# A change to a kernel

A Trainium2 kernel in Tile. Each change is traced through the code before it is run; then its result is given, and at the end why.

## The inputs

From the reference program:

~~~python
D_MODEL = 1024
BATCH = 1
SEQ = 256
DEPTH = 2
D_FF = 2816
DEEPNORM_ALPHA = (2.0 * DEPTH) ** 0.25
DEEPNORM_BETA = (8.0 * DEPTH) ** -0.25
LN_EPS = 1e-5
RMS_EPS = 1e-6
CONV_K = 4
GDN_QK_HEADS = 4
GDN_V_HEADS = 8
GDN_DK = 128
GDN_DV = 128
GDN_CHUNK = 64
GDN_QK_W = GDN_QK_HEADS * GDN_DK
GDN_V_W = GDN_V_HEADS * GDN_DV
GDN_CONV_DIM = 2 * GDN_QK_W + GDN_V_W
SSD_D_INNER = D_MODEL
SSD_HEADDIM = 64
SSD_HEADS = SSD_D_INNER // SSD_HEADDIM
SSD_GROUPS = 2
SSD_STATE = 128
SSD_CHUNK = 128
SSD_CONV_DIM = SSD_D_INNER + 2 * SSD_GROUPS * SSD_STATE
HYB_IN = GDN_CONV_DIM + GDN_V_W + 2 * GDN_V_HEADS + SSD_D_INNER + SSD_CONV_DIM + SSD_HEADS
HYB_OUT = GDN_V_W + SSD_D_INNER
NSA_HEADS = 16
NSA_GROUPS = 2
NSA_DK = 64
NSA_DV = 64
ROPE_DIM = NSA_DK // 4
ROPE_THETA = 500000.0
CMP_LEN = 32
CMP_STRIDE = 16
CMP_HIDDEN = 256
SEL_LEN = 64
SEL_TOPK = 8
SEL_LOCAL = 2
FORCE_SCORE = 1e4
WINDOW = 512
Q_BLOCK = 128
kernel_name = 'hybrid_gdn_ssd_nsa_macaron_deepnorm'
~~~

The reference program's inputs, by name, type and shape:

~~~text
x: float32 [1, 256, 1024]
positions: int32 [1, 256]
ln_g: float32 [2, 3, 1024]
ln_b: float32 [2, 3, 1024]
ffn_w_in: float32 [2, 2, 1024, 5632]
ffn_w_out: float32 [2, 2, 2816, 1024]
hyb_w_in: float32 [1, 1024, 5664]
gdn_conv_w: float32 [1, 4, 2048]
gdn_a_log: float32 [1, 8]
gdn_dt_bias: float32 [1, 8]
gdn_norm_w: float32 [1, 128]
ssd_conv_w: float32 [1, 4, 1536]
ssd_conv_b: float32 [1, 1536]
ssd_a_log: float32 [1, 16]
ssd_dt_bias: float32 [1, 16]
ssd_d: float32 [1, 16]
ssd_norm_w: float32 [1, 1024]
hyb_w_out: float32 [1, 2048, 1024]
nsa_w_in: float32 [1, 1024, 1840]
nsa_cmp_pos: float32 [1, 2, 32, 64]
nsa_cmp_w1: float32 [1, 2, 2048, 256]
nsa_cmp_w2: float32 [1, 2, 256, 64]
nsa_w_out: float32 [1, 1024, 1024]
~~~

## The kernel

This version passes the check below. Parts that the changes do not touch are left out, as marked.

~~~python
import math
from contextlib import ExitStack
import numpy as np
import concourse.bass as bass
import concourse.tile as tile
from concourse import mybir
F32 = mybir.dt.float32
F32R = mybir.dt.float32r
I32 = mybir.dt.int32
AF = mybir.ActivationFunctionType
OP = mybir.AluOpType
AX = mybir.AxisListType.X
AX2 = mybir.AxisListType.XY
PSUM = bass.MemoryType.PSUM
P = 128
T = 256
D = 1024
KD = D // P
DFF = 2816
ALPHA = (2.0 * 2) ** 0.25
LN_EPS = 1e-5
RAW, M4 = 4, 36
CAPS = {
    "raw": (RAW, "SB"), "m4": (M4, "SB"), "x": (2, "SB"),
    "cv": (3, "SB"),
    "dr": (1, bass.MemoryType.DRAM),
    "ps": (2, bass.MemoryType.PSUM), "mp": (2, bass.MemoryType.PSUM), "acc": (4, bass.MemoryType.PSUM),
}
QUOTAS = {"M": None, "S": (8, 8), "Z": (4, 4), "L": (4, 4), "G": (4, 4), "P": (5, 5), "Q": (5, 5), "D": (4, 4), "W": (12, 24), "R": (8, 8)}
KEPT = ("L", "G")
SHARE = {"tensor": 1.0}
NSA_SB = (("acc",), ("acc", "ps"), ("ps",), ("ps",))
FIRST_BASE, FIRST_STEP, FIRST_X = 36, (2, 2), 1024
CATCH = 1
W_HYB, W_NSA = (60.0, 140.0, 25.0, 40.0, 15.0), (50.0, 60.0, 80.0, 10.0)
KEEP_WARM = 5500
PATTERN = ["RRRSRSRR", "RSRRSRR", "RSRRSRR", "RSRRSRR"]
def H3(t, h):
    return t.rearrange("p (h t) -> p h t", h=h)
DEBUG = None
TRACE = None
class Tl:
    def __init__(self, tag, shape, dtype, name, stream, quota, space):
        self.tag, self.shape, self.dtype, self.name = tag, list(shape), dtype, name
        self.stream, self.quota, self.space = stream, quota, space
        self.real = None
        self.acc = []
        self.left = 0
        self.end = 0.0
        self.order = None
        self.slot_free = None
        self.readers = {}
    def view(self):
        n = 1
        for s in self.shape[1:]:
            n *= s
        return V(self, (), 0, self.shape[0], np.arange(n, dtype=np.int32).reshape(self.shape[1:]), self.dtype)
class V:
    def __init__(self, t, chain, p0, p1, ids, dtype):
        self.t, self.chain, self.p0, self.p1, self.ids, self.dtype = t, chain, p0, p1, ids, dtype
    @property
    def shape(self):
        return [self.p1 - self.p0] + list(self.ids.shape)
    def _new(self, step, ids, p0=None, p1=None, dtype=None):
        return V(self.t, self.chain + (step,), self.p0 if p0 is None else p0, self.p1 if p1 is None else p1, ids,
                 dtype or self.dtype)
    def __getitem__(self, key):
        k = key if isinstance(key, tuple) else (key,)
        a, b, st = k[0].indices(self.p1 - self.p0)
        assert st == 1
        return self._new(("get", key), self.ids[k[1:]], self.p0 + a, self.p0 + b)
    def rearrange(self, pat, **sizes):
        def toks(s):
            out, cur = [], None
            for w in s.replace("(", " ( ").replace(")", " ) ").split():
                if w == "(":
                    cur = []
                elif w == ")":
                    out.append(cur)
                    cur = None
                elif cur is None:
                    out.append([w])
                else:
                    cur.append(w)
            return out
        left, right = (toks(s) for s in pat.split("->"))
        assert left[0] == right[0] and len(left[0]) == 1
        dims = {}
        for grp, n in zip(left[1:], self.ids.shape, strict=True):
            known = 1
            free = None
            for w in grp:
                if w in sizes:
                    dims[w] = sizes[w]
                    known *= sizes[w]
                else:
                    assert free is None
                    free = w
            if free is not None:
                dims[free] = n // known
        names = [w for g in left[1:] for w in g]
        x = self.ids.reshape([dims[w] for w in names])
        x = x.transpose([names.index(w) for g in right[1:] for w in g])
        shape = []
        for g in right[1:]:
            n = 1
            for w in g:
                n *= dims[w]
            shape.append(n)
        return self._new(("re", pat, sizes), x.reshape(shape))
    def to_broadcast(self, shape):
        return self._new(("bc", list(shape)), np.broadcast_to(self.ids, shape[1:]))
    def spread(self, n):
        v = self._new(("all", n), self.ids)
        v.n = n
        return v
    def bitcast(self, dt):
        return self._new(("bit", dt), self.ids, dtype=dt)
# ... lines 119 to 135 left out
class Plan:
    SEM = 150.0
    LAT = {"tensor": dict(tensor=0.0, vector=197.0, scalar=197.0, gpsimd=224.0, sync=250.0),
# ... lines 139 to 141 left out
    LATE = 84.0
    SWITCH = 1300.0
    def __init__(self):
        self.ops = []
        self.tiles = []
        self.base = 0
        self.gate = None
        for e in ("tensor", "vector", "scalar", "gpsimd", "sync"):
            setattr(self, e, _Eng(self, e))
    def tile(self, tag, shape, dtype, name, stream="", quota=None, space="SB"):
        t = Tl(tag, shape, dtype, name, stream, quota, space)
        self.tiles.append(t)
        return t.view()
# ... lines 155 to 203 left out
    def price(self, op, eng, fn, args, kw):
        def n(a):
            return a.ids.size
        ps = lambda a: isinstance(a, V) and a.t.space == bass.MemoryType.PSUM
        if eng == "tensor":
# ... lines 209 to 211 left out
            N, M = r.ids.size, l.ids.size
# ... lines 213 to 221 left out
        N = n(args[0]) if isinstance(args[0], V) else n(args[1])
        if isinstance(args[1] if len(args) > 1 else None, V):
            N = max(N, n(args[1]))
# ... lines 225 to 250 left out
    def latency(self, op, eng, to):
        late = eng == "tensor" and not op.quad and op.args[1].dtype != F32R and op.args[2].ids.size <= P
        return self.LAT[eng][to] + (self.LATE if late and to != "tensor" else 0.0)
    @staticmethod
    def quadrant(op):
        l, r = op.args[1:3]
        return l.p1 - l.p0 <= 64 or (op.fn != "transpose" and l.dtype != F32R and l.ids.size <= 64)
    @staticmethod
    def port(eng, fn, args):
        if eng == "gpsimd":
            return fn in ("tensor_tensor", "tensor_copy") and args[-1] is not OP.pow
        if eng != "vector":
            return False
        sb = [isinstance(a, V) and a.t.space == "SB" for a in args]
        if fn == "tensor_tensor":
            return sb[1] and sb[2]
        if fn == "scalar_tensor_tensor":
            return sb[1] and sb[3]
        return fn in ("tensor_copy", "tensor_scalar") and sb[0] and sb[1]
    TURN = 150.0
    TABLES = {"Exp": "exp", "Silu": "silu", "Sin": "silu"}
# ... lines 272 to 312 left out
        def pending_before(tag, stream, idx):
            for k, q in queues.items():
                if k[0] == tag and k[1] != stream and k[1] not in KEPT and heads[k] < len(q) and q[heads[k]].order < idx:
                    return True
            return False
        def release_ready(op):
            for e in [op.eng] + [a[0] for a in (op.alts or [])]:
                ready[e].append(op)
# ... lines 321 to 346 left out
        def try_tag(tag):
            n = -1
            while n != len(granted):
                n = len(granted)
                for k in queues:
                    if k[0] == tag:
                        try_alloc(k)
        def deps_done(op):
            for t in list(op.alloc or []):
                if t.slot_free is not None:
                    op.alloc.remove(t)
                    op.ready = max(op.ready, t.slot_free)
            if op.alloc:
                for t in op.alloc:
                    blocked[(t.tag, t.stream)].setdefault(id(t), []).append(op)
                for tag in {t.tag for t in op.alloc}:
                    try_tag(tag)
            else:
                release_ready(op)
# ... lines 366 to 434 left out
                    if l.dtype == F32R and run:
                        c += 28.0 if run > 1 else 13.0
                    run = 0
                tick = int(st / 3413.3)
                if tick < 4 and activity.get(tick - 1, 0) < 3060:
                    c *= 2
                cols = r.ids.size * (1 if fn == "matmul" and l.dtype == F32R else 4) * (l.p1 - l.p0) / 128
                activity[tick] = activity.get(tick, 0) + cols
                recent.append((st, cols))
                if len(recent) > 400:
                    del recent[:200]
            if e == "scalar" and op.table:
                table = op.table
            if self.port(eng, fn, args):
                port = st + c
            op.start = st
            if fn == "dma_start":
                dma_free = max(dma_free, st + 1300) + op.nbytes / 360.0
                op.end = dma_free + 600
                free[e] = st + c
            else:
                op.end = st + c
                free[e] = st + c
            order.append((eng, fn, args, kw))
            op.fn, op.eng = fn, eng
            left -= 1
            for s in op.succ:
                lat = 400.0 if fn == "dma_start" else self.latency(op, eng, s.eng)
                s.ready = max(s.ready, op.end + lat)
                s.ndep -= 1
                if s.ndep == 0:
                    deps_done(s)
            for t in op.banks:
                t.readers[eng] = op.end
            for t in op.tiles:
                t.left -= 1
                t.end = max(t.end, op.end + self.SEM)
                if t.left == 0:
                    free_slots[t.tag].append(t.end)
                    live[(t.tag, t.stream)] -= 1
                    try_tag(t.tag)
        self.span = max(op.end for op in ops)
        return order
    table_pen = 400
    turn_pen = 1000000
    def emit(self, tc, pools, order):
        nc = tc.nc
        count = 0
        with tc.manual_schedule():
            for eng, fn, args, kw in order:
                def res(a):
                    nonlocal count
                    if not isinstance(a, V):
                        return a
                    t = a.t
                    if t.real is None:
                        pool, bufs = pools[t.tag]
                        count += 1
                        t.real = pool.tile(t.shape, t.dtype, name=f"{t.name}_{count}", tag=t.tag)
                    return a.real()
                r = getattr(getattr(nc, eng), fn)(*[res(a) for a in args], **{k: res(a) for k, a in kw.items()})
                if DEBUG is not None:
                    DEBUG(r, eng, fn, args)
class _Eng:
    def __init__(self, plan, name):
        self._plan, self._name = plan, name
    def __getattr__(self, fn):
        return lambda *args, **kw: self._plan.add(self._name, fn, args, kw)
class _Gate:
    def __init__(self, plan, idx):
        self.plan, self.idx = plan, idx
    def __enter__(self):
        self.plan.gate = self.idx
    def __exit__(self, *a):
        self.plan.gate = None
class K:
    NT = 2
    LAG = 5
    HOME = ("raw", "raw")
    RSTREAM = "R"
    BY_DMA = ("T1", "T2", "T3", "T4")
    def __init__(self, plan, ins, caps):
        self.nc = self.plan = plan
        self.i = ins
        self.caps = caps
        self.consts()
    def one(self, shape, name, dtype=F32, bufs=1):
        tag = "c_" + name
        self.caps.setdefault(tag, (bufs, "SB"))
        return self.plan.tile(tag, shape, dtype, name, stream="")
    def sm(self, shape, name, bufs=1, dtype=F32):
        n = 1
        for s in shape[1:]:
            n *= s
        if self.arena is None or self.arena[1] + n > 1024:
            self.arena = [self.m4(1024, "arena"), 0]
        t, o = self.arena
        self.arena[1] += n
        v = t[:shape[0], o:o + n]
        if dtype != F32:
            v = v.bitcast(dtype)
        if len(shape) > 2:
            names = "abcdef"[:len(shape) - 1]
            v = v.rearrange(f"p ({' '.join(names)}) -> p {' '.join(names)}", **dict(zip(names, shape[1:])))
        return v
    def m4(self, n, name, stream="M", dtype=F32):
        quota = QUOTAS[stream]
        return self.plan.tile("m4", [P, 1024], dtype, name, stream=stream, quota=quota)[:, :n]
    def pair(self, name):
        t = self.plan.tile("cv", [P, 2 * T], F32, name)
        return t[:, :T], t[:, T:]
    def bank(self, tag):
        return self.plan.tile(tag, [P, 512], F32, tag, space=bass.MemoryType.PSUM)
    def consts(self):
        nc = self.nc
        self.ones = self.one([P, P], "ones")
        nc.gpsimd.memset(self.ones, 1.0)
        def sel(name, op, cm, cj):
            m = self.one([P, P], name)
            nc.gpsimd.affine_select(m, self.ones, pattern=[[cj, P]], compare_op=op, fill=0.0, base=0,
                                    channel_multiplier=cm)
            return m
        self.zeros = self.one([P, P], "zeros")
        nc.gpsimd.memset(self.zeros, 0.0)
        self.ident = sel("ident", OP.is_equal, 1, -1)
        self.m_le = sel("m_le", OP.is_ge, -1, 1)
        self.m_lt = sel("m_lt", OP.is_gt, -1, 1)
        self.m_gt = sel("m_gt", OP.is_gt, 1, -1)
        self.mhalf = self.one([P, 1], "mhalf")
        nc.vector.memset(self.mhalf, -0.5)
    def copy(self, out, in_):
        self.plan.add("scalar", "activation", (out, in_, AF.Copy), {}, alts=[("vector", "tensor_copy", (out, in_), {})])
    def zero(self, t):
        n = int(t.ids.size) // P
        if len(t.shape) == 3:
            t = t.rearrange("p a b -> p (a b)")
        self.nc.sync.dma_start(H3(t, n), self.zeros[:, None, :].to_broadcast([P, n, P]))
    def split(self, hi, lo, src):
        self.copy(hi, src)
        self.nc.vector.tensor_tensor(lo, src, hi.bitcast(F32), OP.subtract)
    def unit(self, srcs, parts):
        raw = self.plan.tile("raw", [P, 2048], F32, "raw", stream="W")
        for dst, src in srcs:
            self.nc.sync.dma_start(dst(raw), src)
        out = []
        for f in parts:
            v = f(raw)
            n = int(v.ids.size)
            shape = v.shape
            hi = self.m4(n, "whi", "W", F32R)
            lo = self.m4(n, "wlo", "W", F32R)
            if len(shape) == 3:
                hi, lo = (t.rearrange("p (a b) -> p a b", a=shape[1]) for t in (hi, lo))
            self.split(hi, lo, v)
            out.append((hi, lo))
        return out
    def unit_cols(self, w, c0, n):
        v3 = lambda r: r[:, :KD * n].rearrange("p (k n) -> p k n", k=KD)
        parts = [lambda r, e=e: v3(r)[:, :, e * P:(e + 1) * P] for e in range(n // P)]
        return self.unit([(v3, w[:, :, c0:c0 + n])], parts)
    def unit_rows(self, w, k0, nk, c0, n):
        v3 = lambda r: r[:, :nk * n].rearrange("p (k n) -> p k n", k=nk)
        g = min(nk, 1024 // n)
        out = self.unit([(v3, w[:, k0:k0 + nk, c0:c0 + n])],
                        [lambda r, e=e: v3(r)[:, e:e + g, :] for e in range(0, nk, g)])
        return [(hi[:, k, :], lo[:, k, :]) for hi, lo in out for k in range(g)]
    def tok_weights(self, w, c0, n):
        nk = 2048 // n
        out = []
        for k0 in range(0, KD, nk):
            out += self.unit_rows(w, k0, min(nk, KD), c0, n)
        return out
    def pair_weights(self, w, c0, c1, n):
        out = []
        for k0 in range(0, KD, 4):
            raw = self.plan.tile("raw", [P, 2048], F32, "raw", stream="W")
            step = FIRST_STEP[k0 // 4] if self.first else 4
            self.first = self.first and k0 == 0
            for e in range(0, 4, step):
                for g, c in enumerate((c0, c1)):
# ... lines 615 to 623 left out
    def mm3(self, out, a, b, start, stop, **kw):
        (ah, al), (bh, bl) = a, b
        mm = self.nc.tensor.matmul
        mm(out, ah, bh, start=start, stop=False, **kw)
        mm(out, ah, bl, start=False, stop=False, **kw)
        mm(out, al, bh, start=False, stop=stop, **kw)
    def new_x(self, name="x"):
        t = self.plan.tile("x", [P, KD, 2, 2, P], F32R, "x", stream="")
        return [t[:, :, 0], t[:, :, 1], t]
# ... lines 633 to 646 left out
    def xk(self, x, k):
        return tuple(x[e][:, k].rearrange("p b t -> p (b t)") for e in range(2))
    def xb(self, x, b, k):
        return x[0][:, k, b, :], x[1][:, k, b, :]
    def proj_two(self, x, ws, tags):
        out = [self.bank(tag) for tag in tags]
        mm = self.nc.tensor.matmul
        for ps, w in zip(out, ws):
            for k in range(KD):
                mm(ps, w[0][:, k, :], x[2][:, k].rearrange("p h b t -> p (h b t)"), start=k == 0, stop=False)
        for ps, w in zip(out, ws):
            for k in range(KD):
                mm(ps[:, :T], w[1][:, k, :], self.xk(x, k)[0], start=False, stop=k == KD - 1)
        return out
    def add_two(self, out, ps):
        self.nc.scalar.activation(out, ps[:, T:], AF.Copy)
        self.nc.vector.tensor_tensor(out, ps[:, :T], out, OP.add)
    def two_steps(self, x, w, ps):
        mm = self.nc.tensor.matmul
        for k in range(KD):
            mm(ps, w[0][:, k, :], x[2][:, k].rearrange("p h b t -> p (h b t)"), start=k == 0, stop=False)
            yield
        for k in range(KD):
            mm(ps[:, :T], w[1][:, k, :], self.xk(x, k)[0], start=False, stop=k == KD - 1)
            yield
    def proj_steps(self, x, w, ps):
        for k in range(KD):
            self.mm3(ps, (w[0][:, k, :], w[1][:, k, :]), self.xk(x, k), k == 0, k == KD - 1)
            yield
# ... lines 676 to 696 left out
    def proj_tok(self, x, b, w, ps):
        for _ in self.proj_tok_steps(x, b, w, ps):
            pass
    def proj_tok_steps(self, x, b, w, ps):
        mm = self.nc.tensor.matmul
        for k in range(KD):
            xh, xl = self.xb(x, b, k)
            mm(ps, xh, w[k][0], start=k == 0, stop=False)
            mm(ps, xl, w[k][0], start=False, stop=False)
            yield
        for k in range(KD):
            mm(ps, self.xb(x, b, k)[0], w[k][1], start=False, stop=k == KD - 1)
            if k % 2:
                yield
    def late(self):
        return _Gate(self.plan, self.mark)
    def ln_params(self, l, j):
        g = self.m4(D, "lng", "W")
        bb = self.m4(D, "lnb", "W")
        for t, n in ((g, 'ln_g'), (bb, 'ln_b')):
            self.nc.sync.dma_start(t, self.i[n][l, j:j + 1, :].partition_broadcast(P).rearrange("p a d -> p (a d)"))
        return g, bb
# ... lines 719 to 740 left out
    def scale_h(self, b):
        for c in range(2):
            s = slice(c * 512, (c + 1) * 512)
            self.nc.scalar.activation(self.ah[b][:, s], self.ah[b][:, s], AF.Copy, scale=ALPHA)
    def out_terms(self, acc, terms, first, last, then):
        n = len(terms)
        def go(b, f, c):
            st, w = terms[f]
            cs = slice(c * 512, (c + 1) * 512)
            self.mm3(acc[b][c], st(b), (w[0][:, cs], w[1][:, cs]), first and f == 0, last and f == n - 1)
        cut = max(0, n - self.LAG) if last else n
        for f in range(cut):
# ... lines 753 to 761 left out
    def sums_of_tokens(self, x):
        nc, t = self.nc, x[2]
        a = [self.m4(1024, "xf") for n in range(2)]
        part = lambda v, n: v[:, n * 512:(n + 1) * 512].rearrange("p (k t) -> p k t", k=4)
        a12, a11, a22, a21 = part(a[0], 0), part(a[0], 1), part(a[1], 0), part(a[1], 1)
        for v, b, k in ((a21, 1, 0), (a22, 1, 4), (a11, 0, 0), (a12, 0, 4)):
            self.tt(v, t[:, k:k + 4, 0, b, :].bitcast(F32), t[:, k:k + 4, 1, b, :].bitcast(F32), OP.add)
        self.tt(a22, a21, a22, OP.subtract)
        self.tt(a21, a11, a21, OP.subtract)
        self.tt(a11, a11, a22, OP.subtract)
        self.tt(a12, a12, a11, OP.subtract)
        hi, lo = ([self.m4(1024, n, dtype=F32R) for _ in range(2)] for n in ("sgh", "sgl"))
        for n in (1, 0):
            self.split(hi[n], lo[n], a[n])
        out = {}
        for name, n, c in (("5", 1, 0), ("7", 1, 1), ("2", 0, 1), ("3", 0, 0)):
            out[name] = [(part(hi[n], c)[:, k, :], part(lo[n], c)[:, k, :]) for k in range(4)]
        for b in range(2):
            for c in range(2):
                out["a%d%d" % (b + 1, c + 1)] = [self.xb(x, b, 4 * c + k) for k in range(4)]
        return out
    def block(self, st, w, c0, c1):
        nc, V = self.nc, self.nc.vector
        part = {}
        for h in range(2):
            for r in range(2):
                pair = None
                if self.HOME[r] == "raw":
                    pair = self.plan.tile("raw", [P, 2048], F32, "raw", stream="W")
# ... lines 791 to 795 left out
        A, B, C, D = (self.bank(tag) for tag in ("ps", "ps", "mp", "mp"))
        e1, e2 = self.m4(1024, "e1"), self.m4(1024, "e2")
        lh, rh = slice(0, 512), slice(512, 1024)
        def form(n, h):
            left, right = part["b11", h], part["b12", h]
            to, more = {"T1": (left, right), "T3": (right, part["b22", h]), "T2": (left, part["b22", h]),
                        "T4": (left, part["b21", h])}.get(n, (None, None))
            if to is not None:
                if n in self.BY_DMA:
                    nc.gpsimd.dma_start(to, more, accum_op=OP.add)
                else:
                    V.tensor_tensor(to, to, more, OP.add)
            src = part.get((n, h), right if n == "T3" else left)
            hi, lo = self.m4(1024, "whi", "W", F32R), self.m4(1024, "wlo", "W", F32R)
            self.split(hi, lo, src)
            return hi, lo
        def product(bank, a, n, start, stop):
            for h in range(2):
                hi, lo = form(n, h)
                for k in range(2):
                    cs = slice(k * 512, (k + 1) * 512)
                    self.mm3(bank, st[a][2 * h + k], (hi[:, cs], lo[:, cs]), start and h + k == 0, stop and h + k == 2,
                             **({} if start else {"skip_group_check": True}))
        product(A, "a11", "b11", True, True)
        product(B, "5", "T1", True, True)
        self.copy(e1[:, lh], A)
        product(A, "a12", "b21", False, True)
        self.copy(e1[:, rh], B)
        product(C, "7", "T3", True, True)
        nc.scalar.activation(e2[:, lh], A, AF.Silu)
        V.tensor_tensor(e1[:, rh], e1[:, rh], C, OP.subtract)
        product(B, "3", "b22", False, True)
        product(D, "2", "T2", True, True)
        V.tensor_tensor(e1[:, lh], D, e1[:, lh], OP.subtract)
        product(C, "a22", "T4", False, True)
        yield
        V.tensor_tensor(e2[:, rh], B, e1[:, lh], OP.add)
        V.tensor_tensor(e2[:, lh], e2[:, lh], e2[:, rh], OP.mult)
        V.tensor_tensor(e1[:, rh], e1[:, rh], e1[:, lh], OP.add)
        V.tensor_tensor(e1[:, lh], C, e1[:, lh], OP.subtract)
        nc.scalar.activation(e1[:, lh], e1[:, lh], AF.Silu)
        V.tensor_tensor(e1[:, lh], e1[:, lh], e1[:, rh], OP.mult)
        g = [self.m4(1024, "g", "G", F32R).rearrange("p (f t) -> p f t", f=4) for _ in range(2)]
        for b, src in enumerate((e2, e1)):
            pt = self.bank("mp")
            for f in range(4):
                nc.tensor.transpose(pt[:, f * P:(f + 1) * P], src[:, f * P:(f + 1) * P], self.ident)
            self.split(*(t[:, :, b * P:(b + 1) * P] for t in g), pt.rearrange("p (f t) -> p f t", f=4))
        yield [(g[0][:, f, :], g[1][:, f, :]) for f in range(4)]
    def accs(self):
        return [[self.bank("acc") for c in range(2)] for b in range(2)]
    def ffn(self, l, j, x, then):
        nc = self.nc
        w_in = self.i['ffn_w_in'][l, j].rearrange("(k p) n -> p k n", p=P)
        w_out = self.i['ffn_w_out'][l, j].rearrange("(k p) n -> p k n", p=P)
        acc = self.accs()
        NF = DFF // P
        NT = 1 if self.first else self.NT
        pairs = {}
        def gtiles(f):
            if f // 2 not in pairs:
                pairs[f // 2] = self.m4(1024, "g", "G", F32R).rearrange("p (a t) -> p a t", a=4)
            v = pairs[f // 2]
            return v[:, f % 2 * 2, :], v[:, f % 2 * 2 + 1, :]
        def out_mm(b, f, g, wo, cols=range(2)):
            for c in cols:
                cs = slice(c * 512, (c + 1) * 512)
                bs = slice(b * P, (b + 1) * P)
                self.mm3(acc[b][c], (g[0][:, bs], g[1][:, bs]), (wo[0][:, cs], wo[1][:, cs]), f == 0, f == NF - 1)
        steps = []
        for s in range(NT):
            steps.append(self.pair_weights(w_in, s * 256, DFF + s * 256, 256))
        gts = {}
        both = None
        if NT == 1:
            both = [self.bank("ps") for b in range(2)]
            for k0 in range(0, KD, 2):
                for lo in range(2):
                    for b in range(2):
                        for k in range(k0, k0 + 2):
                            xh, xl = self.xb(x, b, k)
                            if lo:
                                nc.tensor.matmul(both[b], xh, steps[0][k][1], start=False, stop=k == KD - 1)
                            else:
                                nc.tensor.matmul(both[b], xh, steps[0][k][0], start=k == 0, stop=False)
                                nc.tensor.matmul(both[b], xl, steps[0][k][0], start=False, stop=False)
        for b in range(2):
            for s in range(NT):
                if both:
                    ps = both[b]
                else:
                    ps = self.bank("ps")
                    self.proj_tok(x, b, steps[s], ps)
                sg = self.pair("sg")[0]
                nc.scalar.activation(sg, ps[:, :256], AF.Silu)
                nc.vector.tensor_tensor(sg, ps[:, 256:], sg, OP.mult)
                pt = self.bank("mp")
                for e in range(2):
                    nc.tensor.transpose(pt[:, e * P:(e + 1) * P], sg[:, e * P:(e + 1) * P], self.ident)
                for e in range(2):
                    if b == 0:
                        gts[2 * s + e] = gtiles(2 * s + e)
                    gh, gl = gts[2 * s + e]
                    self.split(gh[:, b * P:(b + 1) * P], gl[:, b * P:(b + 1) * P], pt[:, e * P:(e + 1) * P])
            self.scale_h(b)
        todo = []
        late = []
        def flush(keep):
            while len(todo) > keep:
                f, g, wo = todo.pop(0)
                out_mm(0, f, g, wo)
                if f >= NF - self.LAG:
                    late.append((f, g, wo))
                else:
                    out_mm(1, f, g, wo)
        st = None
        s = NT
        self.count = getattr(self, "count", -1) + 1
        for n, kind in enumerate(PATTERN[self.count]):
            if n == 3:
                self.mark = len(self.plan.ops) - 1
            if kind == "S":
                if st is None:
                    st = self.sums_of_tokens(x)
                go = self.block(st, w_in, s * 256, DFF + s * 256)
                next(go)
                wo = self.unit_rows(w_out, 2 * s, 2, 0, D) + self.unit_rows(w_out, 2 * s + 2, 2, 0, D)
                flush(0)
                todo += [(2 * s + f, g, wo[f]) for f, g in enumerate(next(go))]
                s += 2
                continue
            wg = self.unit_cols(w_in, s * 256, 256)
            wu = self.unit_cols(w_in, DFF + s * 256, 256)
            if s == NT:
                for m in range(NT):
                    wo = self.unit_rows(w_out, 2 * m, 2, 0, D)
                    todo += [(2 * m + e, gts[2 * m + e], wo[e]) for e in range(2)]
            banks = self.proj_two(x, (wg[0], wu[0], wg[1], wu[1]), ("ps", "ps", "mp", "mp"))
            wo = self.unit_rows(w_out, 2 * s, 2, 0, D)
            for e in range(2):
                f = 2 * s + e
                sg, up = self.pair("sg")
                self.add_two(sg, banks[2 * e])
                nc.scalar.activation(sg, sg, AF.Silu)
                self.add_two(up, banks[2 * e + 1])
                nc.vector.tensor_tensor(sg, sg, up, OP.mult)
                g = gtiles(f)
                self.split(g[0], g[1], sg)
                flush(1 - e)
                if e:
                    todo.append((f - 1, hold, wo[0]))
                    todo.append((f, g, wo[1]))
                hold = g
            s += 1
        flush(0)
        then(0, acc)
        for c in range(2):
            for f, g, wo in late:
                out_mm(1, f, g, wo, [c])
        then(1, acc)
    def row(self, n, name, srcs):
        t = self.sm([P, n], name)
        o = 0
        for s in srcs:
            m = s.shape[-1]
            with self.late():
                self.nc.sync.dma_start(t[:, o:o + m], s.partition_broadcast(P).rearrange("p a d -> p (a d)"))
            o += m
        return t
    def level_masks(self):
        nc = self.nc
        lm = self.sm([P, 2, 32], "lm")
        for lev in (4, 5):
            n = 1 << lev
            nb = 32 // n
            for c in range(2):
                v = lm[c * 64:(c + 1) * 64, lev - 4, :].rearrange("p (j i) -> p j i", i=n)
                o = self.ones[c * 64:(c + 1) * 64, :32].rearrange("p (j i) -> p j i", i=n)
                nc.gpsimd.affine_select(v, o, pattern=[[-2 * n, nb], [0, n]], compare_op=OP.is_ge, fill=0.0,
                                        base=-n, channel_multiplier=1)
                nc.gpsimd.affine_select(v, v, pattern=[[2 * n, nb], [0, n]], compare_op=OP.is_ge, fill=0.0,
                                        base=2 * n - 1, channel_multiplier=-1)
        hm = self.sm([P, 2], "hm")
        nc.vector.tensor_reduce(hm, self.ident.rearrange("p (q a c) -> p a q c", a=2, c=16), AX2, OP.add)
        return lm, hm
    def conv_tile(self, ps, cw, off, n, c, bias, dst):
        nc = self.nc
        w = lambda k: cw[:, off + k * n + c:off + k * n + c + 1]
        cv, src = self.pair("cv")
        if ps.ids.size > T:
            self.add_two(src, ps)
        else:
            nc.scalar.activation(src, ps, AF.Copy)
        if bias is None:
            nc.scalar.activation(cv, src, AF.Copy, scale=w(3))
        else:
            nc.scalar.activation(cv, src, AF.Identity, scale=w(3), bias=bias)
        for d in (1, 2, 3):
            nc.vector.scalar_tensor_tensor(cv[:, d:], src[:, :T - d], w(3 - d), cv[:, d:], OP.mult, OP.add)
        nc.scalar.activation(dst, cv, AF.Silu)
    def sigmoid(self, dst, src):
        V = self.nc.vector
        V.tensor_scalar(dst, src, -1.0, 87.0, OP.mult, OP.min)
        self.nc.scalar.activation(dst, dst, AF.Exp)
        V.tensor_scalar(dst, dst, 1.0, None, OP.add)
        V.reciprocal(dst, dst)
    def decays(self, cum, r0, cs, dst):
        nc = self.nc
        nc.sync.dma_start(dst.rearrange("p h t -> p (h t)"), cum[r0:r0 + 8, :].spread(P))
        for q in range(2):
            for h in range(q * 4, q * 4 + 4):
                nc.scalar.activation(dst[:, h, :], dst[:, h, :], AF.Relu, scale=-1.0, bias=cs[:, h:h + 1])
            d = dst[:, q * 4:q * 4 + 4, :]
            nc.scalar.activation(d, d, AF.Exp, scale=-1.0)
    def z_gate(self, x, w_in, c0, zs):
        ws = [self.tok_weights(w_in, c0 + c * 512, 512) for c in range(2)]
        for b in range(2):
            for c in range(2):
                ps = self.bank("ps")
                self.proj_tok(x, b, ws[c], ps)
                self.nc.scalar.activation(zs[b][:, c * 512:(c + 1) * 512], ps, AF.Silu)
    def z_gate_steps(self, x, w_in, c0, zs, gated):
        for c in range(2):
            w = self.tok_weights(w_in, c0 + c * 512, 512)
            for b in range(2):
                ps = self.bank("ps")
                for k in range(KD):
                    self.mm3(ps, self.xb(x, b, k), w[k], k == 0, k == KD - 1)
                    yield
                z = zs[b][:, c * 512:(c + 1) * 512]
                self.nc.scalar.activation(z, ps, AF.Copy)
                self.nc.scalar.activation(z, z, AF.Silu)
            gated.append(c)
    def hybrid(self, x, then):
        self.arena = None
        nc, i = self.nc, self.i
        V = nc.vector
        w_in = i['hyb_w_in'][0].rearrange("(k p) n -> p k n", p=P)
        w_out = i['hyb_w_out'][0].rearrange("(k p) n -> p k n", p=P)
        lm, hm = self.level_masks()
        two = lambda t: t.rearrange("p (h r) -> p h r", r=2)
# ... lines 1037 to 1105 left out
        E = self.sm([P, 3, 2, 24], "E")
# ... lines 1107 to 1112 left out
        cum = self.plan.tile("dr", [48, P], F32, "cum", space=bass.MemoryType.DRAM)
# ... lines 1114 to 1116 left out
        def gdn_conv(dests, banks=("ps", "ps")):
            for n in range(0, len(dests), 2):
                w = self.unit_cols(w_in, dests[n][0] * P, 256)
                for e in range(2):
                    c, dst = dests[n + e]
                    ps = self.bank(banks[e])
                    wide = c < 8
                    if not wide:
                        ps = ps[:, :T]
                    yield from (self.two_steps if wide else self.proj_steps)(x, w[e], ps)
                    self.conv_tile(ps, cw, 0, 16, c, None, dst)
# ... lines 1128 to 1159 left out
        def delta():
            for b in range(2):
                tb = slice(b * P, (b + 1) * P)
                DT = H3(self.m4(1024, f"DT{b}"), 8)
# ... lines 1164 to 1172 left out
                AT = H3(self.m4(1024, f"AT{b}"), 8)
# ... lines 1174 to 1179 left out
            QS = [slice(32 * Q, 32 * Q + 32) for Q in range(4)]
# ... lines 1181 to 1205 left out
            for b, d in enumerate(blk):
                Y = H3(self.m4(1024, f"Y{b}"), 8)
                self.zero(Y)
                XT = self.m4(1024, f"XT{b}")
# ... lines 1210 to 1223 left out
            def spread(q, b):
                with _Gate(self.plan, len(self.plan.ops) - 1):
                    gs[q, b] = H3(self.m4(1024, "G", "D"), 8)
                    self.decays(cum, b * 24 + 8 + q * 8, cs[:, b, 8 + q * 8:16 + q * 8], gs[q, b])
            CP = [slice(0, 64), slice(64, 128)]
# ... lines 1229 to 1269 left out
            def lower(b, h):
                d = blk[b]
                nc.tensor.matmul(pT[b][64:128, h * 64:(h + 1) * 64], d['AT'][0:64, h, 64:128], d['X'][0:64, h, :],
                                 start=True, stop=True)
            def upper(b, h):
                d = blk[b]
                nc.tensor.matmul(pY[b][0:64, h * 64:(h + 1) * 64], d['T'][64:128, h, :], d['Y'][64:128, h, 64:128],
                                 start=True, stop=True)
            def shift(b):
                self.copy(blk[b]['T'][64:128], H3(pT[b], 8)[64:128])
            def reduce(b):
                y = blk[b]['Y'][0:64, :, 64:128]
                V.tensor_tensor(y, y, H3(pY[b], 8)[0:64], OP.subtract)
# ... lines 1283 to 1306 left out
            S = None
            neg = self.sm([P, 8], "neg")
            V.tensor_scalar(neg, eg[:, 1, 0:8], -1.0, None, OP.mult)
            for b, d in enumerate(blk):
# ... lines 1311 to 1333 left out
                if b == 0:
                    S = H3(self.m4(1024, "S"), 8)
# ... lines 1336 to 1416 left out
        def gate():
            yield from self.z_gate_steps(x, w_in, 3088, zs, gated)
        def space2():
# ... lines 1420 to 1422 left out
            for q in range(2):
# ... lines 1424 to 1429 left out
                for b in range(2):
# ... lines 1431 to 1447 left out
                    G = gs[q, b]
# ... lines 1449 to 1478 left out
        def out_a():
# ... lines 1480 to 1482 left out
            for s in range(4):
                wo = self.unit_rows(w_out, 2 * s, 2, 0, D)
                for e in range(2):
                    for b in range(2):
                        for c in range(2):
                            cs = slice(c * 512, (c + 1) * 512)
                            self.mm3(acc[b][c], self.xb(oT[0], b, 2 * s + e), (wo[e][0][:, cs], wo[e][1][:, cs]),
                                     s + e == 0, False)
                        yield
        self.weave(list(zip((delta(), space(), gate(), space2(), out_a()), W_HYB)))
        terms = []
        for s in range(4):
            wo = self.unit_rows(w_out, 8 + 2 * s, 2, 0, D)
            terms += [((lambda b, k=2 * s + e: self.xb(oT[1], b, k)), wo[e]) for e in range(2)]
        self.out_terms(acc, terms, False, True, lambda b: then(b, acc))
    def rope_tables(self):
# ... lines 1499 to 1517 left out
        M = 1.5 * 2.0 ** 23
# ... lines 1519 to 1535 left out
    def tt(self, out, a, b, op):
        self.plan.add("gpsimd", "tensor_tensor", (out, a, b, op), {}, alts=[("vector", "tensor_tensor", (out, a, b, op), {})])
    def rope(self, x, b, heads):
        c, s = (t[:, b, None, :].to_broadcast([P, heads, 8]) for t in self.cs)
        x1, x2 = x[:, :, 0:8], x[:, :, 8:16]
        tmp = self.sm([P, 4, 8, 8], "rtmp", bufs=2)
        a, d, e, f = (tmp[:, n, :heads, :] for n in range(4))
        self.tt(a, x1, c, OP.mult)
        self.tt(d, x2, s, OP.mult)
        self.tt(e, x2, c, OP.mult)
        self.tt(f, x1, s, OP.mult)
        self.tt(x1, a, d, OP.subtract)
        self.tt(x2, e, f, OP.add)
    def nsa(self, x, then):
        self.arena = None
        nc, i = self.nc, self.i
        V = nc.vector
        w_in = i['nsa_w_in'][0].rearrange("(k p) n -> p k n", p=P)
        BIG = 2.0 ** 100
# ... lines 1555 to 1567 left out
        def chunk(r):
            out = []
            for k0, nk in ((0, 6), (6, 2)):
                v3 = lambda t, nk=nk: t[:, :nk * 280].rearrange("p (k n) -> p k n", k=nk)
                ks = slice(k0, k0 + nk)
                parts = self.unit([(lambda t, v3=v3: v3(t)[:, :, 0:256], w_in[:, ks, 1280 + r * 256:1536 + r * 256]),
                                   (lambda t, v3=v3: v3(t)[:, :, 256:280], w_in[:, ks, 1792 + r * 24:1816 + r * 24])],
                                  [lambda t, v3=v3, e=e: v3(t)[:, e:min(e + 3, nk), :] for e in range(0, nk, 3)])
                out += [(hi[:, k, :], lo[:, k, :]) for hi, lo in parts for k in range(hi.shape[1])]
            return out
# ... lines 1578 to 1581 left out
        def kv(b):
            for r in range(2):
                ps = self.bank("ps")
                yield from self.proj_tok_steps(x, b, ws[r], ps[:, :280])
                nc.scalar.activation(ktok[:, b, r, :, 0, :], H3(ps[:, :128], 2), AF.Copy)
                self.copy(vtok[:, b, r, :], ps[:, 128:256])
                self.copy(gat[:, b, r * 24:(r + 1) * 24], ps[:, 256:280])
# ... lines 1589 to 1601 left out
        def blk(name, w):
            m = self.sm([P, P // w], name)
            nc.gpsimd.affine_select(m, self.ones[:, :P // w], pattern=[[-w, P // w]], compare_op=OP.is_ge, fill=0.0,
                                    base=0, channel_multiplier=1)
            nc.gpsimd.affine_select(m, m, pattern=[[w, P // w]], compare_op=OP.is_ge, fill=0.0,
                                    base=w - 1, channel_multiplier=-1)
            return m
# ... lines 1609 to 1640 left out
        def keys(b):
            self.rope(ktok[:, b, :, :, 0, :].rearrange("p r g d -> p (r g) d"), b, 4)
            nc.gpsimd.tensor_copy(ktok[:, b, :, :, 1, :], ktok[:, b, :, :, 0, :])
            pt = self.bank("mp")
            for r in range(2):
                for g in range(2):
                    o = (g * 2 + r) * P
                    nc.tensor.transpose(pt[:, o:o + P], ktok[:, b, r, g].rearrange("p c d -> p (c d)"), self.ident)
            tb = slice(b * P, (b + 1) * P)
            self.split(kd[0][:, :, :, tb], kd[1][:, :, :, tb], pt.rearrange("p (g r t) -> p g r t", g=2, r=2))
        wq = self.tok_weights(w_in, 0, 512)
        done = set()
        def wait(*what):
            while not done.issuperset(what):
                yield 'wait'
        def dense():
            for b in range(2):
                yield from kv(b)
                if b == 1:
                    yield from compress_in()
                yield from queries(0, wq, [b])
                keys(b)
                self.sigmoid(gat[:, b], gat[:, b])
                done.add(("k", b))
                self.scale_h(b)
                yield
            yield from queries(1, self.tok_weights(w_in, 512, 512), range(2))
        kcb = self.sm([P, 2, 2, 16], "kcb")
        vbd = self.m4(1024, "vbd").rearrange("p (g n d) -> p g n d", g=2, n=8)
        F = self.m4(1024, "F").rearrange("p (v g t) -> p v g t", v=2, g=2)
        X = self.m4(1024, "X").rearrange("p (v k g c) -> p v k g c", v=2, k=16, g=2)
# ... lines 1672 to 1765 left out
        HALF = [slice(0, 64), slice(64, 128)]
        SB, turn = NSA_SB, [0]
        def attend(g, b):
            N = (b + 1) * P
            per = 2 - b
            gv = gat[:, b, :].rearrange("p (h two r) -> p two r h", two=2, r=3)
            PT = {}
            for half in range(2):
                sc = self.sm([P, 2, 2, 4], "asum", bufs=4)
                tiles = []
                for h0 in range(0, 4, per):
                    ps = self.bank(SB[2 * g + b][turn[0] % len(SB[2 * g + b])])
                    turn[0] += 1
                    s4 = ps.rearrange("p (h r t) -> p h r t", h=per, r=2)
                    first = True
                    if b == 0:
                        nc.tensor.matmul(ps, idr, mr.rearrange("p a t -> p (a t)"), start=True, stop=False)
                        first = False
                    for n in range(per):
                        h = 2 * (h0 + n) + half
                        for c in range(2):
                            last = b == 0 and n == per - 1 and c == 1
                            nc.tensor.matmul(s4[:, n], qs[b][g][:, h, :], kd[c][:, g, :, :N], start=first, stop=last)
                            first = False
                    if b == 1:
                        nc.tensor.matmul(s4[:, 0, :, P:], idr, mr[:, :2, :], start=False, stop=True)
# ... lines 1792 to 1830 left out
            po = self.bank(("acc", "mp")[g])
            first = True
            for r in range(2):
                for kb in range(b + 1):
                    yield
                    for half in range(2):
                        nc.tensor.matmul(po[HALF[half]], vtok[:, kb, r, g * 64:(g + 1) * 64], PT[half, r, kb],
                                         start=first, stop=False)
                    first = False
            yield from wait(("c", b))
            yield
# ... lines 1842 to 1845 left out
        def attention():
            for g in range(2):
                for b in range(2):
                    yield from wait(("k", b), ("q", g, b))
                    yield from attend(g, b)
                    done.add(("o", g, b))
        def compressed():
            yield from compress()
            for b in range(2):
                yield from wait(("q", 0, b), ("q", 1, b))
                yield from cmp_probs(b)
        w_out = i['nsa_w_out'][0].rearrange("(k p) n -> p k n", p=P)
        acc = []
        def term(t):
            parts = self.unit_rows(w_out, 2 * t, 2, 0, D)
            return [((lambda b, k=2 * t + e: self.xb(oT, b, k)), parts[e]) for e in range(2)]
        def outs():
# ... lines 1863 to 1877 left out
    def run(self, stages):
        nc = self.nc
        self.ah = [None, None]
        self.first = True
        x = self.new_x()
        warm = self.bank("acc")
        def spin(*heads):
            for n in heads:
                nc.tensor.matmul(warm[:, :n * P], self.ones, self.ones[:, None, :].to_broadcast([P, n, P]),
                                 start=True, stop=True)
# ... lines 1888 to 1905 left out
            def then(b, acc, s, state=state, last=last, l=l, idx=idx):
                if b == 0:
                    state['x'] = None if last else self.new_x()
                    state['gb'] = self.ln_params(l, idx)
                self.layer_norm(b, acc, s, state['gb'], state['x'], last)
# ... lines 1911 to 1925 left out
SPLIT, SHIFT = 4900, 10
HOMES = [38, 1389, 3572, 4905, 6238, 7367]
ORDER = {
# ... lines 1929 to 1982 left out
def group(n):
    return (n + SHIFT * (n >= SPLIT)) // 6
STAGES = [('ffn', 0, 0, 0), ('hyb', 0, 0, 1), ('ffn', 0, 1, 2), ('ffn', 1, 0, 0), ('nsa', 1, 0, 1), ('ffn', 1, 1, 2)]
def program(tc, ctx, ins, stages):
    caps = dict(CAPS)
    plan = Plan()
    K(plan, ins, caps).run(stages)
    order = plan.order({k: n for k, (n, _) in caps.items()})
    pools = {}
    for tag, (n, space) in caps.items():
        kw = dict(space=dict(PSUM=PSUM, DRAM=bass.MemoryType.DRAM)[space]) if space != "SB" else {}
        pools[tag] = (ctx.enter_context(tc.tile_pool(name="t_" + tag, bufs=n, **kw)), n)
    plan.emit(tc, pools, order)
    return plan
_INS = ['x', 'positions', 'ln_g', 'ln_b', 'ffn_w_in', 'ffn_w_out', 'hyb_w_in', 'gdn_conv_w', 'gdn_a_log',
        'gdn_dt_bias', 'gdn_norm_w', 'ssd_conv_w', 'ssd_conv_b', 'ssd_a_log', 'ssd_dt_bias', 'ssd_d',
        'ssd_norm_w', 'hyb_w_out', 'nsa_w_in', 'nsa_cmp_pos', 'nsa_cmp_w1', 'nsa_cmp_w2', 'nsa_w_out']
def kernel(**inputs):
# ... lines 2001 to 2004 left out
    for name in _INS:
# ... lines 2006 to 2009 left out
        ins[name] = nc.dram_tensor(f"in_{name}_dram", a.shape, mybir.dt.from_np(a.dtype), kind="ExternalInput").ap()
    ins['out'] = nc.dram_tensor("out_0_dram", (1, T, D), F32, kind="ExternalOutput").ap()
# ... lines 2012 to 2016 left out
~~~

## The check

Each version is built for the chip and then run in the instruction-level simulator with its race detector on. The run must end, and the outputs must be finite and agree with the reference within bounds. A version can fail by a data race, a semaphore race, a deadlock, NaN or inf, wrong values, a read of memory that it has not written, or a refusal by the build. The simulator fills memory that was never written with NaN and refuses most reads of bytes that still belong to an earlier tile. Tile gives a tile its slot at its first write; tiles of one tag take their slots in the order in which the code first writes them, while other ready work may be reordered; a deadlock over slots is found when the kernel is built.

## Change 1, to the kernel above

~~~diff
--- before.py
+++ after.py
@@ -34,7 +34,7 @@
 CATCH = 1
 W_HYB, W_NSA = (60.0, 140.0, 25.0, 40.0, 15.0), (50.0, 60.0, 80.0, 10.0)
 KEEP_WARM = 5500
-PATTERN = ["RRRSRSRR", "RSRRSRR", "RSRRSRR", "RSRRSRR"]
+PATTERN = ["RRRSRSRR", "SRSRRS", "SRSRRS", "SRSRRS"]
 def H3(t, h):
     return t.rearrange("p (h t) -> p h t", h=h)
 DEBUG = None
@@ -512,7 +512,7 @@
     LAG = 5
     HOME = ("raw", "raw")
     RSTREAM = "R"
-    BY_DMA = ("T1", "T2", "T3", "T4")
+    BY_DMA = ("T1", "T2", "T3")
     def __init__(self, plan, ins, caps):
         self.nc = self.plan = plan
         self.i = ins
@@ -908,6 +908,10 @@
                     late.append((f, g, wo))
                 else:
                     out_mm(1, f, g, wo)
+        def first():
+            for m in range(NT):
+                wo = self.unit_rows(w_out, 2 * m, 2, 0, D)
+                todo.extend((2 * m + e, gts[2 * m + e], wo[e]) for e in range(2))
         st = None
         s = NT
         self.count = getattr(self, "count", -1) + 1
@@ -919,6 +923,8 @@
                     st = self.sums_of_tokens(x)
                 go = self.block(st, w_in, s * 256, DFF + s * 256)
                 next(go)
+                if n == 0:
+                    first()
                 wo = self.unit_rows(w_out, 2 * s, 2, 0, D) + self.unit_rows(w_out, 2 * s + 2, 2, 0, D)
                 flush(0)
                 todo += [(2 * s + f, g, wo[f]) for f, g in enumerate(next(go))]
@@ -926,10 +932,8 @@
                 continue
             wg = self.unit_cols(w_in, s * 256, 256)
             wu = self.unit_cols(w_in, DFF + s * 256, 256)
-            if s == NT:
-                for m in range(NT):
-                    wo = self.unit_rows(w_out, 2 * m, 2, 0, D)
-                    todo += [(2 * m + e, gts[2 * m + e], wo[e]) for e in range(2)]
+            if n == 0:
+                first()
             banks = self.proj_two(x, (wg[0], wu[0], wg[1], wu[1]), ("ps", "ps", "mp", "mp"))
             wo = self.unit_rows(w_out, 2 * s, 2, 0, D)
             for e in range(2):
~~~

### Trace

1. The diff, hunk by hunk.
   - `PATTERN`: entries 1 to 3 change from "RSRRSRR" to "SRSRRS". This moves the columns of `w_in`, the rows of `w_out`, the tiles of streams W, G and M in `m4`, `raw`, and banks `ps`, `mp`, `acc`.
   - `BY_DMA` loses "T4". In `form`, T4 goes from `nc.gpsimd.dma_start(..., accum_op=OP.add)` to `V.tensor_tensor(to, to, more, OP.add)`.
   - A new closure `first()` loads `w_out` rows for `m in range(NT)` and extends `todo`.
   - The S branch calls `first()` after `next(go)` when `n == 0`.
   - The R branch replaces the `if s == NT` block by `if n == 0: first()`.

2. Coverage of DFF. NF = 2816 // 128 = 22, so s must run from NT to 11. Entry 0 has NT = 1: six R and two S give 1 + 6 + 4 = 11. Entries 1 to 3 have NT = 2: three S and three R give 2 + 6 + 3 = 11.
   By hand for "SRSRRS": S at s=2 (f 4..7), R at 4 (8, 9), S at 5 (10..13), R at 7 (14, 15), R at 8 (16, 17), S at 9 (18..21). The last column slice starts at 9*256 = 2304 and spans 512, ending at 2816. The last row tiles are 18..21 of 22. Nothing is skipped or read out of bounds.

3. Is the first accumulation still f = 0? With S at n = 0: `next(go)`, then `first()` puts f = 0..3 into `todo`, then the `wo` of f = 4..7, then `flush(0)`. That flush runs `out_mm` for f = 0 with `f == 0` as start, on all four `acc` banks, before f = 1..3. Only then does `todo` get 4..7. With R at n = 0 (entry 0), s equals NT exactly at n = 0, so the new test selects the same trip as the old one. `first()` is called once per ffn in either branch.

4. The end of the chain. The old pattern ended in R, the new one in S. At n = 5, `todo` holds 16 and 17. `flush(0)` runs 16 for both b, and runs 17 for b = 0 only, because 17 >= 22 - 5 puts it in `late`. Then 18..21 are appended. After the loop, `flush(0)` runs 18..21 for b = 0, with f = 21 as stop, and appends all to `late`. `then(0, acc)` follows, then b = 1 gets 17..21 with stop at 21. Each bank sees every f once, with the stop last.

5. Names. `first` is a local function; the flag is `self.first`, a different name. `gts` is filled for 2*s + e over s < NT before the loop, so `gts[2 * m + e]` exists. `todo.extend` mutates the list without rebinding. `wo` inside `first` is local, and the S branch assigns its own `wo` afterwards. `hold` is still set at e = 0 before e = 1 uses it. `n == 3` still occurs in a six-letter string, so `self.mark` is set.

6. T4 on VectorE. For T4, `to` is `left` and `more` is `part["b21", h]`. Both are float32 data in `raw` (`HOME` is "raw" twice); the lines that build `part` are left out. The accumulating DMA took the same two views with matching shapes, and `split(hi, lo, src)` already reads `left` with ScalarE or VectorE against a [128, 1024] tile.
   Legality: two SBUF inputs starting at partition 0 share a quadrant, so the two-input hang in the Trainium skill's VectorE page does not arise. The output is identical to in0, with no shifted overlap, and `tensor_tensor` has no 2-port mode that would split the pattern.

7. Is T4 ordered after T2? `left` is written by T1's DMA accumulate, read by `split`, written by T2's, read by T2's `split`, then written by VectorE. DMA to VectorE is a cross-engine RAW/WAW, and ScalarE's possible read is a WAR. All of it is ordinary tile access that Tile tracks and guards with semaphores; the DMA page's warning about an accumulate beside another access is met by that wait. The value is the same sum, so the algebra of `block` is unchanged.

8. Stream G, quota (4, 4). At n = 0 of entries 1 to 3, `gtiles` holds two tiles (pairs 0 and 1, four f) and the block adds two `g`: four, exactly the quota. R at n = 1 needs a fifth, but f = 0..3 were already issued by `flush(0)`, and their `out_mm` needs no later G tile. S at n = 2: `flush(0)` frees R's pair before `g`. At the end, the pair of 16/17 plus two S tiles make three. No cycle appears here.

9. Stream W, quota (12, 24). At n = 0, `first()` takes 4 f × 2 = 8 tiles and S's `wo` takes 8 more before the flush in program order: 16. Could the quota of 12 block? If only 12 fit, f = 0..3 already have theirs, their `out_mm` depend on no further W tile, and finishing them frees eight. At the end, `late` keeps f 17..21, so 10 W tiles, plus two of `ln_params`: 12, the same as with the old ending, where f 17..21 were late too. In `raw`, the block's four tiles are released by its own products, none of which needs the later `wo`.

10. Stream M. `sums_of_tokens` now starts at n = 0 and its four hi/lo tiles live until n = 5, longer than before; the two `xf` end after their splits. With the two `ah` of stream L and `e1`, `e2`, M and L need about ten of 36 at their peak inside the ffn; W's quota lets W take up to 24, and with G's 4 the four could ask for 38. These are caps, not reservations, and W tiles are freed by matmuls that take hi/lo pairs. `try_alloc` is left out, so how the tail of the hybrid or nsa M tiles competes cannot be closed by count. Both S blocks of the passing patterns made the same kinds of request, but that does not prove the new order.

11. PSUM. The block takes `ps`, `ps`, `mp`, `mp`, all of `ps` and `mp`. The preceding projections' `ps` and `pt` are released by readers that need no block bank. The later `pt` in `mp` follows the last read of D and then C in program order. The `start` flags in `product` are untouched, and A, B, C each hold whole-bank groups read out under Tile's ordering.

12. `ORDER`, `HOMES`, `group` look keyed by operation number, and the number of operations per ffn changes. Their use is left out. If they only set priorities, dependencies still hold, and a bad key would cost time; a slot deadlock through them cannot be excluded on the printed lines.

13. Weighing. Index coverage, start/stop flags, new names and the VectorE operand all close. The riskiest new access is VectorE's in-place add on `left` after T2's DMA accumulate, closed by Tile's tracking of `V.tensor_tensor(to, to, more, OP.add)`. What remains is a possible slot deadlock from the unseen allocator with S first, which no printed line shows. The third S per ffn adds some rounding, with hi/lo splits keeping it small. The forecast is a pass.

Verdict before the run: it passes the check (chance of passing: 77 in 100).

### Result

The version passed the check.

## Why change 1 passed

A near version read memory that it had not written, or went out of bounds:

~~~text
RuntimeError: Attempt to read data for psum tensor acc_783_4849 (id: 187) accessed memory that's potentially conflicting with
  - acc_595_3851 (line 493, 
~~~

From that version to this one:

~~~diff
--- before.py
+++ after.py
@@ -909,4 +909,8 @@
                 else:
                     out_mm(1, f, g, wo)
+        def first():
+            for m in range(NT):
+                wo = self.unit_rows(w_out, 2 * m, 2, 0, D)
+                todo.extend((2 * m + e, gts[2 * m + e], wo[e]) for e in range(2))
         st = None
         s = NT
@@ -920,4 +924,6 @@
                 go = self.block(st, w_in, s * 256, DFF + s * 256)
                 next(go)
+                if n == 0:
+                    first()
                 wo = self.unit_rows(w_out, 2 * s, 2, 0, D) + self.unit_rows(w_out, 2 * s + 2, 2, 0, D)
                 flush(0)
@@ -927,8 +933,6 @@
             wg = self.unit_cols(w_in, s * 256, 256)
             wu = self.unit_cols(w_in, DFF + s * 256, 256)
-            if s == NT:
-                for m in range(NT):
-                    wo = self.unit_rows(w_out, 2 * m, 2, 0, D)
-                    todo += [(2 * m + e, gts[2 * m + e], wo[e]) for e in range(2)]
+            if n == 0:
+                first()
             banks = self.proj_two(x, (wg[0], wu[0], wg[1], wu[1]), ("ps", "ps", "mp", "mp"))
             wo = self.unit_rows(w_out, 2 * s, 2, 0, D)
~~~

The riskiest place is the first `out_mm` of an ffn whose pattern starts with S. The code starts each `acc` bank only where `f == 0`, the start argument in `out_mm`. So f = 0 must enter `todo` first.

In the near version only the R branch loads f = 0..3, under `if s == NT`. With "SRSRRS" and NT = 2, the S at n = 0 runs at s = 2 and then does `s += 2`. The first R comes at s = 4, and s never equals 2 again. Terms 0..3 are never queued. The first matmul into `acc` is f = 4, with start false.

The message names an `acc` tile whose read meets bytes of an older `acc` tile. Likely the reader is that accumulating matmul; the message does not say so.

The passing version calls `first()` when `n == 0` in either branch. In S the call stands before `flush(0)` and before 4..7 are appended, so f = 0 opens all four banks.

By the Trainium skill's page on PSUM, a matmul without `first_mm` adds to old data wherever the bit is set. On a chip the near version would also lack terms 0..3 (not run).

The trace in hindsight. The forecast was right. Step 3 decided it: it puts f = 0..3 into `todo` ahead of `flush(0)` and keeps f = 0 as the start. It did not say that the old `s == NT` test is missed once S comes first, and step 13 named the VectorE add as the riskiest access instead.

Two statements are too wide. Step 13, "The third S per ffn": entry 0 keeps two S; only entries 1 to 3 have three. Step 12, "the number of operations per ffn changes": entry 0 has the same pattern and only swaps the T4 operation.

Steps 9, 10 and 12 rested on the left-out allocator and `ORDER` use; the pass shows that no slot deadlock arose in this build.

To carry over. When a reordered pattern lets another branch run first, check that one-time work guarded by a counter such as `s == NT` is still reached, and that the matmul with the start flag is still issued first into each accumulator bank.
